# A change to a kernel

A Trainium2 kernel in Tile for eight cores. Each change is traced through the code before it is run; then its result is given, and at the end why.

## The inputs

From the reference program:

~~~python
D_MODEL = 1024
BATCH = 1
SEQ = 256
DEPTH = 1
ATTN_HEADS = 8
ATTN_WIDTH = D_MODEL // 2
ATTN_HEAD_DIM = ATTN_WIDTH // ATTN_HEADS
MLSTM_HEADS = 4
MLSTM_WIDTH = D_MODEL - ATTN_WIDTH
MLSTM_HEAD_DIM = MLSTM_WIDTH // MLSTM_HEADS
IN_COLS = 3 * ATTN_WIDTH + 2 * MLSTM_WIDTH
CONV_WIDTH = 4
MLSTM_CHUNK = 64
MOBA_BLOCK = 256
MOBA_TOPK = 3
MOBA_QCHUNK = 32
D_FF = ((8 * D_MODEL // 3 + 127) // 128) * 128
N_MOD = 9
EPS = 1e-6
kernel_name = 'hymba_moba_mlstm_macaron_adaln'
_first_inputs = setup_float32
_narrow_inputs = setup_float32
~~~

The reference program's inputs, by name, type and shape, before any split over the cores:

~~~text
x: bfloat16 [1, 256, 1024]
c: bfloat16 [1, 1024]
w_ada: bfloat16 [1, 1024, 9216]
b_ada: bfloat16 [1, 9216]
ffn1_norm: bfloat16 [1, 1024]
ffn1_w_gate: bfloat16 [1, 1024, 2816]
ffn1_w_up: bfloat16 [1, 1024, 2816]
ffn1_w_down: bfloat16 [1, 2816, 1024]
mix_norm: bfloat16 [1, 1024]
w_in: bfloat16 [1, 1024, 2560]
conv_w: bfloat16 [1, 4, 512]
conv_b: bfloat16 [1, 512]
w_q_m: bfloat16 [1, 4, 128, 128]
w_k_m: bfloat16 [1, 4, 128, 128]
w_v_m: bfloat16 [1, 4, 128, 128]
w_if: bfloat16 [1, 1536, 8]
b_if: bfloat16 [1, 8]
mlstm_norm: bfloat16 [1, 512]
mlstm_skip: bfloat16 [1, 512]
attn_norm: bfloat16 [1, 512]
w_out: bfloat16 [1, 1024, 1024]
ffn2_norm: bfloat16 [1, 1024]
ffn2_w_gate: bfloat16 [1, 1024, 2816]
ffn2_w_up: bfloat16 [1, 1024, 2816]
ffn2_w_down: bfloat16 [1, 2816, 1024]
final_norm: bfloat16 [1024]
~~~

## The kernel

This version passes the check below.

~~~python
import math
from concourse import bass, mybir
BF = mybir.dt.bfloat16
FH = mybir.dt.float16
F32 = mybir.dt.float32
I32 = mybir.dt.int32
AF = mybir.ActivationFunctionType
ALU = mybir.AluOpType
AX = mybir.AxisListType
ET = mybir.EngineType
ALL = ("core_a", "core_b", "hbm")
HEAD = ("core_a", "core_b")
EPS = 1e-6
PIECES = ((0, 4), (4, 6), (6, 8))
FFN_IN = ((0, 2), (2, 4), (4, 8))
MIX_IN = ((0, 2), (2, 6), (6, 8))
def input_shard_spec():
    return {
        "x": (None, ALL, None),
        "c": (None, ALL),
        "w_ada": (None, ALL, None),
        "ffn1_w_gate": (None, None, ALL),
        "ffn1_w_up": (None, None, ALL),
        "ffn1_w_down": (None, ALL, None),
        "ffn2_w_gate": (None, None, ALL),
        "ffn2_w_up": (None, None, ALL),
        "ffn2_w_down": (None, ALL, None),
        "conv_w": (None, None, HEAD),
        "conv_b": (None, HEAD),
        "w_q_m": (None, HEAD, None, None),
        "w_k_m": (None, HEAD, None, None),
        "w_v_m": (None, HEAD, None, None),
        "w_if": (None, HEAD, None),
        "mlstm_norm": (None, HEAD),
        "mlstm_skip": (None, HEAD),
    }
def kernel(tc, ins, outs):
    nc = tc.nc
    G = [list(range(8))]
    V, S, PE, GP, SP = nc.vector, nc.scalar, nc.tensor, nc.gpsimd, nc.sync
    def after(dma, ev):
        tc.add_manual_dep(dma.ins, ev.ins.name, mybir.DependencyInfo(mybir.DependencyClass.Sync, mybir.DependencyReason.DATA), reason="load order")
    with (
        tc.sbuf_pool(name="sb", bufs=1) as sb,
        tc.psum_pool(name="pa", bufs=8) as pa,
    ):
        def ps(name):
            return pa.tile([128, 512], F32, name=name, tag="a")
        def pst(name, dt=BF):
            return pa.tile([128, 1024], dt, name=name, tag="a")
        def T(name, shape, dt=F32):
            return sb.tile(list(shape), dt, name=name)
        ag1 = T("ag1", [128, 8, 16])
        ag2 = T("ag2", [128, 8, 8])
        ag3 = T("ag3", [128, 8, 16])
        ag4 = T("ag4", [128, 8, 24])
        ag5 = T("ag5", [128, 8, 8])
        h1a = [T(f"h1{a}", [128, 8, 32 * (b - a)], FH) for a, b in FFN_IN]
        r1 = [T(f"r1{i}", [128, 8, 32 * (b - a)], BF) for i, (a, b) in enumerate(PIECES)]
        h2a = [T(f"h2{a}", [128, 8, 32 * (b - a)], FH) for a, b in MIX_IN]
        gr = T("gr", [128, 8, 4])
        mixar = T("mixar", [128, 4, 32], BF)
        mixmr = T("mixmr", [128, 8, 32], BF)
        h3a = [T(f"h3{a}", [128, 8, 32 * (b - a)], BF) for a, b in FFN_IN]
        r2 = [T(f"r2{i}", [128, 8, 32 * (b - a)], BF) for i, (a, b) in enumerate(PIECES)]
        yall = [T(f"yall{h}", [32, 8, 256], BF) for h in "abcd"]
        shared = [ag1, ag2, ag3, ag4, ag5, *h1a, *r1, *h2a, gr, mixar, mixmr, *h3a, *r2, *yall]
        ct = T("ct", [128, 1], BF)
        ada = T("ada", [128, 9216], BF)
        rows = T("rows", [80, 128], BF)
        wg1, wu1, wg2, wu2 = (T(n, [128, 8, 352], BF) for n in ("wg1", "wu1", "wg2", "wu2"))
        wd1, wd2 = (T(n, [128, 3, 1024], BF) for n in ("wd1", "wd2"))
        win = T("win", [128, 8, 448], BF)
        woa = T("woa", [128, 4, 1024], BF)
        wom = T("wom", [128, 4, 1024], BF)
        xown = T("xown", [32, 1024], BF)
        wqkv = T("wqkv", [128, 3, 128], BF)
        rows2 = T("rows2", [31, 128], BF)
        an = T("an", [128, 4], BF)
        wif = T("wif", [128, 3, 8], BF)
        bif = T("bif", [1, 8], BF)
        with (
            tc.collective(replica_groups=G, shared_outs=[t[:] for t in shared], sems=len(shared)) as cc,
            tc.manual_schedule(engines={ET.PE, ET.Activation, ET.DVE, ET.Pool, ET.SP}),
        ):
            sems = dict(zip([id(t) for t in shared], cc.sems))
            def exchange(dst, src, repeat=None, rearrange=None, sizes=None):
                kw = dict(repeat=repeat) if repeat else dict(rearrange=rearrange)
                s = sems[id(dst)]
                n = cc.remote_dma_broadcast_einops(dst[:], src, remote_sem=s, sizes=sizes, **kw)
                cc.wait_inc(s, n, acquire=[dst[:]])
            def allgather(dst, src):
                exchange(dst, src, repeat="R p f -> S p R f")
            def alltoall(dst, src):
                exchange(dst, src, rearrange="R p S f -> S p R f")
            wa = ins["w_ada"][0]
            def ld(dst, src, ev=None, eng=SP):
                d = eng.dma_start(out=dst, in_=src)
                if ev is not None:
                    after(d, ev)
                return d
            def kp(src):
                return src.rearrange("(k p) f -> p k f", p=128)
            def ld_ada(c0, c1, ev=None):
                ld(ada[:, c0 * 128:c1 * 128], wa[:, c0 * 128:c1 * 128], ev)
            def ld_down(dst, src, ev=None):
                ld(dst[:, 0:2, :], kp(src[0][0:256, :]), ev)
                ld(dst[0:96, 2, :], src[0][256:352, :], ev)
            S.preload_act_table_set("natural_log_exp_and_others")
            ld_ada(0, 16)
            ld(ct[:], ins["c"][0].rearrange("(p o) -> p o", o=1), eng=S)
            ld(xown[:], ins["x"][0])
            ld(rows[0:72, :], ins["b_ada"][0].rearrange("(r f) -> r f", f=128), eng=S)
            ld(rows[72:80, :], ins["ffn1_norm"][0].rearrange("(r f) -> r f", f=128), eng=S)
            wgs, wus = kp(ins["ffn1_w_gate"][0]), kp(ins["ffn1_w_up"][0])
            ld(wg1[:, 0:4], wgs[:, 0:4])
            ld(wif[:], ins["w_if"][0].rearrange("(w p) g -> p w g", p=128))
            ld(wu1[:, 0:2], wus[:, 0:2])
            ident = T("ident", [128, 128], BF)
            identh = T("identh", [128, 128], FH)
            identf = T("identf", [128, 128])
            onesb = T("onesb", [128, 128], BF)
            onesf = T("onesf", [128, 256])
            tri = T("tri", [128, 256])
            ntri = T("ntri", [128, 256])
            mask = T("mask", [128, 256], BF)
            maskT = T("maskT", [128, 384], BF)
            xm = T("xm", [128, 260], FH)
            nonesb = T("nonesb", [1, 128], BF)
            trib = T("trib", [128, 256], BF)
            ntrib = T("ntrib", [128, 256], BF)
            vm = T("vm", [128, 2, 129], BF)
            zrow = T("zrow", [1, 256])
            epst = T("epst", [128, 1])
            lneps = T("lneps", [128, 1])
            dummy = T("dummy", [128, 256], BF)
            V.memset(dummy[:], 0.0)
            GP.memset(ident[:], 0.0)
            GP.affine_select(ident[:], ident[:], pattern=[[1, 128]], compare_op=ALU.not_equal, fill=1.0, base=0, channel_multiplier=-1)
            V.memset(epst[:], EPS)
            V.memset(lneps[:], math.log(EPS))
            V.memset(onesb[:], 1.0)
            V.memset(onesf[:], 1.0)
            V.memset(mask[:], 0.0)
            V.memset(maskT[:], 0.0)
            V.memset(xm[:, 0:4], 0.0)
            V.memset(vm[:, :, 128:129], 1.0)
            V.memset(zrow[:], 0.0)
            V.memset(nonesb[:], -1.0)
            V.memset(ntri[:], -1.0)
            GP.affine_select(tri[:], onesf[:], pattern=[[1, 256]], compare_op=ALU.is_ge, fill=0.0, base=0, channel_multiplier=-1)
            GP.affine_select(ntri[:], ntri[:], pattern=[[1, 256]], compare_op=ALU.is_ge, fill=0.0, base=0, channel_multiplier=-1)
            GP.affine_select(mask[:, 128:256], mask[:, 128:256], pattern=[[-1, 128]], compare_op=ALU.is_ge, fill=1e30, base=0, channel_multiplier=1)
            GP.affine_select(maskT[:, 0:128], maskT[:, 0:128], pattern=[[1, 128]], compare_op=ALU.is_ge, fill=-1e30, base=0, channel_multiplier=-1)
            GP.affine_select(maskT[:, 256:384], maskT[:, 256:384], pattern=[[1, 128]], compare_op=ALU.is_ge, fill=-1e30, base=0, channel_multiplier=-1)
            V.tensor_copy(identh[:], ident[:])
            V.tensor_copy(identf[:], ident[:])
            V.tensor_copy(trib[:], tri[:])
            V.tensor_copy(ntrib[:], ntri[:])
            def warm(n):
                p = ps("warm")
                for _ in range(n):
                    PE.matmul(p[:, 0:256], lhsT=dummy[:, 0:128], rhs=dummy[:], start=True, stop=True)
            def rsqrt(nm, src, scale, shape):
                x, y = T(nm + "x", shape), T(nm + "y", shape)
                S.activation(x[:], src, AF.Ln, scale=scale, bias=epst[0:shape[0], :])
                S.activation(y[:], x[:], AF.Exp, scale=-0.5)
                return y
            mods = T("mods", [128, 72])
            cons = T("cons", [128, 80])
            def ada_mm(c0, c1, nm, copy):
                p = ps(nm + "p")
                n = c1 - c0
                for j in range(n):
                    PE.matmul(p[:, j:j + 1], lhsT=ada[:, (c0 + j) * 128:(c0 + j + 1) * 128], rhs=ct[:], start=True, stop=True)
                snd = T(nm + "s", [128, n])
                return copy(snd[:], p[:, 0:n]), snd
            def ada_piece(c0, c1, dst, nm, copy):
                e, snd = ada_mm(c0, c1, nm, copy)
                allgather(dst, snd[:])
                return e
            def ada_red(c0, c1, src, nm):
                t = T(nm + "t", [128, c1 - c0])
                V.tensor_reduce(t[:], src[:].rearrange("p r c -> p c r"), axis=AX.X, op=ALU.add)
                return t
            def ada_add(c0, c1, t):
                V.tensor_tensor(mods[:, c0:c1], t[:], cons[:, c0:c1], ALU.add)
            def ada_sum(c0, c1, src, nm):
                ada_add(c0, c1, ada_red(c0, c1, src, nm))
            def norm_scale(nm, sc_col, norm):
                t = T(nm, [128, 8])
                V.scalar_tensor_tensor(t[:], in0=mods[:, sc_col:sc_col + 8], scalar=1.0, in1=norm, op0=ALU.add, op1=ALU.mult)
                return t
            ss = T("ss", [32, 2])
            junk = T("junk", [32, 1024], BF)
            warm(12)
            S.activation(junk[:, 0:384], xown[:, 0:384], AF.Square, accum_out=ss[:, 0:1])
            V.scalar_tensor_tensor(junk[:, 384:1024], in0=xown[:, 384:1024], scalar=1.0, in1=xown[:, 384:1024], op0=ALU.mult, op1=ALU.mult, accum_out=ss[:, 1:2])
            ev1, ad1s = ada_mm(0, 16, "ad1", S.copy)
            allgather(ag1, ad1s[:])
            ld(wg1[:, 4:8], wgs[:, 4:8], ev1)
            for j, n in enumerate(("w_q_m", "w_k_m", "w_v_m")):
                ld(wqkv[:, j, :], ins[n][0, 0])
            V.tensor_tensor(ss[:, 0:1], ss[:, 0:1], ss[:, 1:2], ALU.add)
            rst = rsqrt("n1", ss[:, 0:1], 1.0 / 1024, [32, 1])
            warm(4)
            tpc = pst("consT")
            PE.transpose(tpc[:, 0:80], rows[:], ident[0:80, 0:80])
            V.tensor_copy(cons[:], tpc[:, 0:80])
            dg1 = T("dg1", [32, 32], FH)
            V.tensor_scalar(dg1[:], identh[0:32, 0:32], rst[:, 0:1], None, op0=ALU.mult)
            warm(4)
            xT = [ps("xTa"), ps("xTb")]
            for k in range(8):
                PE.matmul(xT[k % 2][:, k * 32:(k + 1) * 32], lhsT=xown[:, k * 128:(k + 1) * 128], rhs=dg1[:], start=True, stop=True)
            warm(7)
            ada_sum(0, 16, ag1, "ad1")
            A1 = norm_scale("A1", 8, cons[:, 72:80])
            for q, (a, b) in enumerate(FFN_IN):
                o = T(f"n1h{q}", [128, 32 * (b - a)], FH)
                for k in range(a, b):
                    src = xT[k % 2][:, k * 32:(k + 1) * 32]
                    dst = o[:, (k - a) * 32:(k - a) * 32 + 32]
                    if k % 2 == 0:
                        V.tensor_scalar(dst, src, A1[:, k:k + 1], mods[:, k:k + 1], op0=ALU.mult, op1=ALU.add)
                    else:
                        evh = S.activation(dst, src, AF.Identity, scale=A1[:, k:k + 1], bias=mods[:, k:k + 1])
                allgather(h1a[q], o[:])
            S.preload_act_table_set("silu_and_others")
            ld(wu1[:, 2:4], wus[:, 2:4], evh)
            ld_ada(16, 24, evh)
            ld(wu1[:, 4:8], wus[:, 4:8], evh)
            ld_down(wd1, ins["ffn1_w_down"], evh)
            def chunk(t, pieces, k):
                for q, (a, b) in enumerate(pieces):
                    if a <= k < b:
                        return t[q][:, :, (k - a) * 32:(k - a) * 32 + 32]
            FT = ((0, 128), (128, 128), (256, 96))
            def ffn(nm, rhs, wg, wu, wd, gcol, recv, mid=None, post=None, halves=((0, 8),)):
                act = T(nm + "act", [128, 3, 256], BF)
                sg = T(nm + "sg", [128, 3, 256])
                hg = T(nm + "hg", [128, 8])
                def half_gate():
                    V.tensor_scalar(hg[:], mods[:, gcol:gcol + 8], 1.0, 0.5, op0=ALU.add, op1=ALU.mult)
                pg = [ps(nm + "pg") for _ in FT]
                for a, b in FFN_IN:
                    for i, (f0, fs) in enumerate(FT):
                        for k in range(a, b):
                            PE.matmul(pg[i][0:fs, 0:256], lhsT=wg[:, k, f0:f0 + fs], rhs=rhs(k), start=k == 0, stop=k == 7)
                        if b == 8:
                            S.activation(sg[0:fs, i, :], pg[i][0:fs, 0:256], AF.Silu)
                S.preload_act_table_set("natural_log_exp_and_others")
                pu = {}
                for a, b in halves:
                    for i, (f0, fs) in enumerate(FT):
                        if a == 0:
                            pu[i] = ps(nm + "pu")
                        for k in range(a, b):
                            PE.matmul(pu[i][0:fs, 0:256], lhsT=wu[:, k, f0:f0 + fs], rhs=rhs(k), start=k == 0, stop=k == 7)
                        if a == 0 and i == 1 and mid:
                            mid()
                        if b == 8:
                            V.tensor_tensor(act[0:fs, i, :], sg[0:fs, i, :], pu[i][0:fs, 0:256], ALU.mult)
                            post(i, half_gate)
                part = [T(f"{nm}part{i}", [128, 8, 32 * (b - a)], BF) for i, (a, b) in enumerate(PIECES)]
                pd = {}
                def down(d, i):
                    f0, fs = FT[i]
                    if d not in pd:
                        pd[d] = [ps(nm + "pd") for _ in range(2 if d == 7 else 1)]
                    n = 256 // len(pd[d])
                    for j, p in enumerate(pd[d]):
                        PE.matmul(p[:, 0:n], lhsT=wd[0:fs, i, d * 128:(d + 1) * 128], rhs=act[0:fs, i, j * n:(j + 1) * n], start=i == 0, stop=i == 2)
                for i in range(2):
                    for d in range(3):
                        down(d, i)
                for d in range(3):
                    down(d, 2)
                for q, (a, b) in enumerate(PIECES):
                    for d in range(a, b):
                        if d >= 3:
                            for i in range(3):
                                down(d, i)
                        m = 8 // len(pd[d])
                        for j, p in enumerate(pd[d]):
                            o = part[q][:, j * m:(j + 1) * m, (d - a) * 32:(d - a) * 32 + 32]
                            pv = p[:, 0:32 * m].rearrange("p (s t) -> p s t", t=32)
                            if (d + (j == 0 and m == 4)) % 2:
                                e = V.tensor_scalar(o, pv, hg[:, d:d + 1], None, op0=ALU.mult)
                            else:
                                S.activation(o, pv, AF.Copy, scale=hg[:, d:d + 1])
                    alltoall(recv[q], part[q][:])
                return e
            def recv_sum(p, recv):
                for r in range(8):
                    PE.matmul(p, lhsT=ident[:], rhs=recv[:, r, :], start=False, stop=r == 7, skip_group_check=True)
            def b3(ap, n=4):
                return ap.unsqueeze(2).to_broadcast([128, n, 32])
            def r3(t, n=4):
                return t[:].unsqueeze(1).to_broadcast([128, n, 32])
            def k3(ap):
                return ap.rearrange("p (k t) -> p k t", t=32)
            class Norm:
                def __init__(self, nm):
                    self.nm = nm
                    self.sq = T(nm + "sq", [128, 256], BF)
                    self.u = T(nm + "u", [128, 256])
                    self.p = ps(nm + "ss")
                def square(self, src, a, b):
                    S.activation(self.sq[:, a * 32:b * 32], src, AF.Square)
                def sum(self, a, b):
                    for k in range(a, b):
                        PE.matmul(self.p[:, 0:32], lhsT=onesb[:], rhs=self.sq[:, k * 32:(k + 1) * 32], start=k == 0, stop=k == 7)
                def scale(self, src, A, a, b):
                    V.tensor_tensor(k3(self.u[:, a * 32:b * 32]), k3(src), b3(A[:, a:b], b - a), ALU.mult)
                def finish(self):
                    self.r = rsqrt(self.nm, self.p[:, 0:32], 1.0 / 1024, [128, 32])
            def norm_send(n, dst, pieces, dt, sh=None):
                n.finish()
                S.preload_act_table_set("silu_and_others")
                o = [T(f"{n.nm}h{q}", [128, 32 * (b - a)], dt) for q, (a, b) in enumerate(pieces)]
                def mul(q, out):
                    a, b = pieces[q]
                    return V.tensor_tensor(k3(out), k3(n.u[:, a * 32:b * 32]), r3(n.r, b - a), ALU.mult)
                def add(q):
                    a, b = pieces[q]
                    return V.tensor_tensor(k3(o[q][:]), k3(n.u[:, a * 32:b * 32]), b3(mods[:, sh + a:sh + b], b - a), ALU.add)
                if sh is None:
                    for q in range(3):
                        e = mul(q, o[q][:])
                        allgather(dst[q], o[q][:])
                else:
                    for q in range(2):
                        mul(q, n.u[:, pieces[q][0] * 32:pieces[q][1] * 32])
                    for q in range(2):
                        add(q)
                        allgather(dst[q], o[q][:])
                    mul(2, n.u[:, pieces[2][0] * 32:pieces[2][1] * 32])
                    e = add(2)
                    allgather(dst[2], o[2][:])
                return e
            vec = T("vec", [128, 31])
            diag = T("diag", [128, 4, 128], BF)
            wT = T("wT", [128, 3, 128], BF)
            wif16 = T("wif16", [128, 3, 16], BF)
            b16 = T("b16", [1, 16], BF)
            wgate = T("wgate", [128, 32], BF)
            bgate = T("bgate", [128, 16])
            w16 = wif16[:].rearrange("p w (h d g) -> p w h d g", h=4, d=2)
            wv8 = wif[:].rearrange("p w (g h) -> p w h g", g=2)
            bi16 = b16[:].rearrange("p (h d g) -> p h d g", h=4, d=2)
            bi8 = bif[:].rearrange("p (g h) -> p h g", g=2)
            pid = SP.partition_id()
            wi = kp(ins["w_in"][0])
            def ld_win(c0, n, off, ev=None):
                ld(win[:, :, c0:c0 + n], wi[:, :, bass.ds(off, n)], ev)
            ld(bif[:], ins["b_if"][0:1, :], evh, eng=GP)
            ld(rows2[0:4, :], ins["conv_w"][0], eng=GP)
            ld(rows2[4:5, :], ins["conv_b"][0:1, :], eng=GP)
            ld(rows2[5:6, :], ins["mlstm_skip"][0:1, :], eng=GP)
            ld(rows2[6:7, :], ins["mlstm_norm"][0:1, :], eng=GP)
            for i, n in enumerate(("mix_norm", "ffn2_norm")):
                ld(rows2[7 + 8 * i:15 + 8 * i, :], ins[n][0].rearrange("(r f) -> r f", f=128), eng=GP)
            ld(rows2[23:31, :], ins["final_norm"].rearrange("(r f) -> r f", f=128), eng=GP)
            ld(an[:], ins["attn_norm"][0].rearrange("(q c) -> q c", c=4), eng=GP)
            def f1_mid():
                ev = ada_piece(16, 24, ag2, "ad2", V.tensor_copy)
                ld_ada(24, 40, ev)
                ld_win(0, 128, 1536 + (pid // 2) * 128)
            red2 = []
            def f1_post(i, half_gate):
                if i == 1:
                    red2.append(ada_red(16, 24, ag2, "ad2"))
                if i == 2:
                    ada_add(16, 24, red2[0])
                    half_gate()
            def f2_post(i, half_gate):
                if i == 0:
                    ada_sum(64, 72, ag5, "ad5")
                    half_gate()
            ev2 = ffn("f1", lambda k: chunk(h1a, FFN_IN, k), wg1, wu1, wd1, 16, r1, mid=f1_mid, post=f1_post, halves=((0, 4), (4, 8)))
            ld_win(320, 128, 2048 + (pid // 2) * 128, ev2)
            ld_win(128, 64, pid * 64)
            ada_piece(24, 40, ag3, "ad3", V.tensor_copy)
            tp, tp2 = pst("prep"), pst("prep2")
            PE.transpose(tp2[:, 0:31], rows2[:], ident[0:31, 0:31])
            V.tensor_copy(vec[:], tp2[:, 0:31])
            for d in range(2):
                for w in range(3):
                    V.tensor_copy(w16[:, w, :, d, :], wv8[:, w])
                V.tensor_scalar(bi16[:, :, d, :], bi8, 0.25, None, op0=ALU.mult)
            ada_sum(24, 40, ag3, "ad3")
            A2 = norm_scale("A2", 32, vec[:, 7:15])
            sh2, bsh = T("sh2", [128, 8], FH), T("bsh", [128, 3])
            V.tensor_copy(sh2[:], mods[:, 24:32])
            x1 = T("x1", [128, 256])
            x1p = [ps(f"f1pr{q}")[:, 0:32 * (b - a)] for q, (a, b) in enumerate(PIECES)]
            n2 = Norm("n2")
            for q, (a, b) in enumerate(PIECES):
                for k in range(a, b):
                    PE.matmul(x1p[q][:, (k - a) * 32:(k - a) * 32 + 32], lhsT=xown[:, k * 128:(k + 1) * 128], rhs=ident[0:32, 0:32], start=k == a, stop=False, skip_group_check=True)
            for q, (a, b) in enumerate(PIECES):
                recv_sum(x1p[q], r1[q])
                n2.square(x1p[q], a, b)
                n2.scale(x1p[q], A2, a, b)
            n2.sum(*PIECES[0])
            n2.sum(*PIECES[1])
            for j in range(3):
                PE.transpose(tp[:, j * 128:(j + 1) * 128], wqkv[:, j, :], ident[:])
            n2.sum(*PIECES[2])
            ev3 = norm_send(n2, h2a, MIX_IN, FH)
            ld_win(192, 64, 1024 + pid * 64, ev3)
            ld_win(256, 64, 512 + pid * 64)
            woas = ins["w_out"][0][0:512, :].rearrange("(q c) f -> q c f", c=4)
            ld(woa[:, 0:2], woas[:, 0:2])
            pw = ps("pwc")
            def shift_bias(j, c0):
                for k in range(8):
                    PE.matmul(pw[:, 48 + j:49 + j], lhsT=win[:, k, c0:c0 + 128], rhs=sh2[:, k:k + 1], start=k == 0, stop=k == 7)
            PE.matmul(pw[:, 32:48], lhsT=onesb[0:1, :], rhs=b16[:], start=True, stop=True)
            shift_bias(0, 0)
            warm(14)
            S.copy(bsh[:, 0:1], pw[:, 48:49])
            S.copy(bgate[:], pw[:, 32:48])
            S.copy(wT[:].rearrange("p a b -> p (a b)"), tp[:, 0:384])
            for q, (a, b) in enumerate(PIECES):
                S.copy(x1[:, a * 32:b * 32], x1p[q])
            for j in range(4):
                V.tensor_scalar(diag[:, j, :], ident[:], vec[:, j:j + 1], None, op0=ALU.mult)
            def proj(p, c0, n, ks=range(8)):
                for k in ks:
                    PE.matmul(p[0:n, 0:256], lhsT=win[:, k, c0:c0 + n], rhs=chunk(h2a, MIX_IN, k), start=k == 0, stop=k == 7)
            p_x, p_z, p_c, p_g, p_qv = (ps(n) for n in ("p_x", "p_z", "p_c", "p_g", "p_qv"))
            proj(p_x, 0, 128, range(0, 2))
            proj(p_z, 320, 128, range(0, 2))
            shift_bias(2, 320)
            proj(p_x, 0, 128, range(2, 8))
            S.copy(bsh[:, 2:3], pw[:, 50:51])
            V.tensor_scalar(xm[:, 4:260], p_x[:, 0:256], bsh[:, 0:1], None, op0=ALU.add)
            proj(p_z, 320, 128, range(2, 8))
            PE.matmul(pw[:, 0:16], lhsT=wT[:, 0, :], rhs=wif16[:, 0, :], start=True, stop=False)
            PE.matmul(pw[:, 0:16], lhsT=wT[:, 1, :], rhs=wif16[:, 1, :], start=False, stop=True)
            PE.matmul(pw[:, 16:32], lhsT=wT[:, 2, :], rhs=wif16[:, 2, :], start=True, stop=True)
            S.copy(wgate[:], pw[:, 0:32])
            for j in range(4):
                PE.matmul(p_c[:, 0:256], lhsT=diag[:, j, :], rhs=xm[:, 1 + j:257 + j], start=j == 0, stop=j == 3)
            xc, zs = T("xc", [128, 256], BF), T("zs", [128, 256])
            S.activation(zs[:], p_z[:, 0:256], AF.Silu, bias=bsh[:, 2:3])
            S.activation(xc[:], p_c[:, 0:256], AF.Silu, bias=vec[:, 4:5])
            S.preload_act_table_set("natural_log_exp_and_others")
            for t in range(2):
                PE.matmul(p_g[:, t * 16:(t + 1) * 16], lhsT=xm[:, 4 + t * 128:132 + t * 128], rhs=wgate[:, 16:32], start=t == 0, stop=False, skip_group_check=True)
            shift_bias(1, 128)
            proj(p_qv, 128, 128, range(0, 4))
            for t in range(2):
                PE.matmul(p_g[:, t * 16:(t + 1) * 16], lhsT=xc[:, t * 128:(t + 1) * 128], rhs=wgate[:, 0:16], start=False, stop=t == 1, skip_group_check=True)
            gs = T("gs", [128, 8, 4])
            ev4 = V.tensor_tensor(gs[:].rearrange("p s (t g) -> p t s g", t=2), p_g[:, 0:32].rearrange("p (t s g) -> p t s g", t=2, s=8), bgate[:].rearrange("p (s g) -> p s g", g=2).unsqueeze(1).to_broadcast([128, 2, 8, 2]), ALU.add)
            alltoall(gr, gs[:])
            ld_ada(40, 64, ev4)
            ld(woa[:, 2:4], woas[:, 2:4])
            ld(wom[:], kp(ins["w_out"][0][512:1024, :]), ev4)
            proj(p_qv, 128, 128, range(4, 8))
            qv = T("qv", [128, 256], BF)
            V.tensor_copy(bsh[:, 1:2], pw[:, 49:50])
            p_k, p_m, p_vm, p_W = ps("p_k"), ps("p_m"), ps("p_vm"), ps("p_W")
            kT = T("kT", [64, 256], BF)
            PE.matmul(p_m[:, 0:256], lhsT=wqkv[:, 0, :], rhs=xc[:], start=True, stop=True)
            PE.matmul(p_m[:, 256:512], lhsT=wqkv[:, 1, :], rhs=xc[:], start=True, stop=True)
            proj(p_k, 256, 64, range(0, 4))
            zn, zsn = T("zn", [128, 256], BF), T("zsn", [128, 256], BF)
            GP.tensor_scalar(zsn[:], zs[:], vec[:, 6:7], None, op0=ALU.mult)
            GP.tensor_scalar(zn[:], xc[:], vec[:, 5:6], None, op0=ALU.mult)
            GP.tensor_tensor(zn[:], zn[:], zs[:], ALU.mult)
            g4 = T("g4", [128, 2, 2])
            ab, el, acol = (T(n, [128, 2]) for n in ("ab", "el", "acol"))
            mnh, mnl, elh, ell, ih = (T(n, [128, 2], FH) for n in ("mnh", "mnl", "elh", "ell", "ih"))
            V.tensor_reduce(g4[:].rearrange("p a b -> p (a b)"), gr[:].rearrange("p (r d) f -> p d f r", d=2)[:, 0], axis=AX.X, op=ALU.add)
            fcol, icol = g4[:, :, 1], g4[:, :, 0]
            S.activation(ab[:], fcol, AF.Abs)
            S.activation(ab[:], ab[:], AF.Exp, scale=-1.0)
            S.activation(elh[:], ab[:], AF.Ln, bias=1.0)
            S.activation(el[:], ab[:], AF.Ln, bias=1.0)
            V.tensor_scalar(mnh[:], fcol, 0.0, None, op0=ALU.min)
            V.tensor_copy(ih[:], icol)
            V.tensor_scalar(qv[:], p_qv[:, 0:256], bsh[:, 1:2], None, op0=ALU.add)
            V.scalar_tensor_tensor(mnl[:], in0=fcol, scalar=0.0, in1=mnh[:], op0=ALU.min, op1=ALU.subtract)
            qm, km = T("qm", [128, 256], BF), T("km", [128, 256], BF)
            S.activation(km[:], p_m[:, 256:512], AF.Copy, scale=128.0 ** -0.5)
            S.copy(qm[:], p_m[:, 0:256])
            tz = pst("zsT")
            zsT = T("zsT", [128, 2, 128], BF)
            p_r, p_F = ps("p_r"), ps("p_F")
            p_s = [ps("p_s0"), ps("p_s1")]
            def row(lhsT, rhs, start, stop):
                PE.matmul(p_r[0:1, 0:256], lhsT=lhsT[:, 0:1], rhs=rhs[:, 0:256], start=start, stop=False, skip_group_check=True)
                PE.matmul(p_r[0:1, 128:256], lhsT=lhsT[:, 1:2], rhs=rhs[:, 0:128], start=False, stop=stop, skip_group_check=True)
            def col(m, rhs, start, stop):
                PE.matmul(p_F[:, 0:2], lhsT=m[:, 0:128], rhs=rhs[:], start=start, stop=False, skip_group_check=True)
                PE.matmul(p_F[:, 1:2], lhsT=m[:, 128:256], rhs=rhs[:, 0:1], start=False, stop=stop, skip_group_check=True)
            def score(t):
                n = 128 * (t + 1)
                PE.matmul(p_s[t][:, 0:n], lhsT=ident[:], rhs=mask[:, 256 - n:256], start=True, stop=False)
                PE.matmul(p_s[t][:, 0:n], lhsT=qv[0:64, t * 128:(t + 1) * 128], rhs=kT[:, 0:n], start=False, stop=True)
            mx, rsum = T("mx", [128, 2]), T("rsum", [128, 2])
            prob = T("prob", [128, 2, 256], BF)
            def row_max(t):
                V.tensor_reduce(mx[:, t:t + 1], p_s[t][:, 0:128 * (t + 1)], axis=AX.X, op=ALU.min)
            def softmax_exp(t):
                n = 128 * (t + 1)
                S.activation(prob[:, t, 0:n], p_s[t][:, 0:n], AF.Exp, scale=-1.0, bias=mx[:, t:t + 1], accum_out=rsum[:, t:t + 1])
            dgr = T("dgr", [128, 2, 128], FH)
            row(mnh, ntrib, True, False)
            for t in range(2):
                PE.matmul(p_r[0:1, t * 128:t * 128 + 128], lhsT=ih[:, t:t + 1], rhs=ident[:], start=False, stop=False, skip_group_check=True)
            proj(p_k, 256, 64, range(4, 6))
            row(elh, trib, False, True)
            proj(p_k, 256, 64, range(6, 8))
            for t in range(2):
                PE.matmul(p_vm[:, t * 128:(t + 1) * 128], lhsT=xm[:, 4 + t * 128:132 + t * 128], rhs=wqkv[:, 2, :], start=True, stop=True)
            PE.matmul(p_W[:, 0:384], lhsT=ident[:], rhs=maskT[:], start=True, stop=False, skip_group_check=True)
            V.tensor_tensor(ell[:], el[:], elh[:], ALU.subtract)
            V.tensor_scalar(kT[:], p_k[0:64, 0:256], -0.125, None, op0=ALU.mult)
            col(trib, mnh, True, False)
            col(trib, mnl, False, False)
            col(ntrib, elh, False, False)
            col(ntrib, ell, False, True)
            score(0)
            mrow = T("mrow", [1, 256], BF)
            V.tensor_tensor_scan(mrow[:], p_r[0:1, 0:256], zrow[:], 0.0, ALU.max, ALU.max)
            V.tensor_tensor(acol[:], icol, p_F[:, 0:2], ALU.subtract)
            row_max(0)
            V.tensor_copy(vm[:, :, 0:128], p_vm[:, 0:256].rearrange("p (a b) -> p a b", a=2))
            tv = pst("vT")
            p_ms = ps("p_ms")
            PE.matmul(p_W[:, 0:256], lhsT=nonesb[:], rhs=mrow[:], start=False, stop=False, skip_group_check=True)
            PE.matmul(p_W[:, 256:384], lhsT=nonesb[:], rhs=mrow[:, 128:256], start=False, stop=True, skip_group_check=True)
            PE.matmul(p_ms[:, 0:256], lhsT=km[:, 0:128], rhs=qm[:], start=True, stop=True)
            PE.matmul(p_ms[:, 256:384], lhsT=km[:, 128:256], rhs=qm[:, 128:256], start=True, stop=True)
            score(1)
            for t in range(2):
                PE.matmul(p_F[:, t:t + 1], lhsT=mrow[:, t * 128:t * 128 + 128], rhs=onesb[0:1, 0:1], start=False, stop=True, skip_group_check=True)
            for t in range(2):
                PE.transpose(tv[:, t * 64:(t + 1) * 64], qv[64:128, t * 128:(t + 1) * 128], ident[64:128, 64:128])
            for t in range(2):
                PE.transpose(tz[:, t * 128:(t + 1) * 128], zsn[:, t * 128:(t + 1) * 128], ident[:])
            v = T("v", [128, 2, 64], BF)
            W, em2 = T("W", [128, 384]), T("em2", [128, 2])
            S.activation(W[:, 0:256], p_W[:, 0:256], AF.Exp, bias=acol[:, 0:1])
            S.activation(W[:, 256:384], p_W[:, 256:384], AF.Exp, bias=acol[:, 1:2])
            softmax_exp(0)
            sT = T("sT", [128, 384], BF)
            V.tensor_tensor(sT[:, 0:256], p_ms[:, 0:256], W[:, 0:256], ALU.mult)
            V.tensor_tensor(sT[:, 256:384], p_ms[:, 256:384], W[:, 256:384], ALU.mult)
            row_max(1)
            softmax_exp(1)
            S.activation(em2[:], p_F[:, 0:2], AF.Exp, scale=-2.0, bias=lneps[:])
            V.tensor_copy(zsT[:].rearrange("p a b -> p (a b)"), tz[:, 0:256])
            V.reciprocal(rsum[:, 0:1], rsum[:, 0:1])
            GP.tensor_scalar(dgr[:, 0, :], identh[:], rsum[:, 0:1], None, op0=ALU.mult)
            p_n = [ps("p_n0"), ps("p_n1")]
            PE.matmul(p_n[0][:, 0:129], lhsT=sT[:, 0:128], rhs=vm[:, 0, :], start=True, stop=True)
            PE.matmul(p_n[1][:, 0:129], lhsT=sT[:, 128:256], rhs=vm[:, 0, :], start=True, stop=False)
            PE.matmul(p_n[1][:, 0:129], lhsT=sT[:, 256:384], rhs=vm[:, 1, :], start=False, stop=True)
            p_ad = ps("ad4p")
            st6, mv, d2, dsq = T("st6", [128, 2, 6]), T("mv", [128, 2, 2]), T("d2", [128, 2]), T("dsq", [128, 2])
            def ad4(a, b):
                for j in range(a, b):
                    PE.matmul(p_ad[:, j:j + 1], lhsT=ada[:, (40 + j) * 128:(41 + j) * 128], rhs=ct[:], start=True, stop=True)
            ad4(0, 20)
            V.bn_stats(st6[:, 0, :], p_n[0][:, 0:128])
            V.tensor_copy(v[:].rearrange("p a b -> p (a b)"), tv[:, 0:128])
            V.reciprocal(rsum[:, 1:2], rsum[:, 1:2])
            V.bn_stats(st6[:, 1, :], p_n[1][:, 0:128])
            V.tensor_scalar(dgr[:, 1, :], identh[:], rsum[:, 1:2], None, op0=ALU.mult)
            tpp = ps("probT")
            PE.matmul(tpp[:, 0:128], lhsT=prob[:, 0, 0:128], rhs=dgr[:, 0, :], start=True, stop=True)
            PE.matmul(tpp[:, 128:256], lhsT=prob[:, 1, 0:128], rhs=dgr[:, 1, :], start=True, stop=True)
            PE.matmul(tpp[:, 256:384], lhsT=prob[:, 1, 128:256], rhs=dgr[:, 1, :], start=True, stop=True)
            ad4(20, 24)
            for t in range(2):
                S.activation(dsq[:, t:t + 1], p_n[t][:, 128:129], AF.Square, scale=EPS ** 0.5)
            for t in range(2):
                V.bn_aggr(mv[:, t, :], st6[:, t, :])
            for t in range(2):
                V.scalar_tensor_tensor(d2[:, t:t + 1], in0=dsq[:, t:t + 1], scalar=em2[:, t:t + 1], in1=mv[:, t, 1:2], op0=ALU.max, op1=ALU.add)
            prT = T("prT", [128, 384], BF)
            S.copy(prT[:], tpp[:, 0:384])
            lnl, rl = T("lnl", [128, 2]), T("rl", [128, 2])
            S.activation(lnl[:], d2[:], AF.Ln)
            S.activation(rl[:], lnl[:], AF.Exp, scale=-0.5)
            ad4s = T("ad4s", [128, 24])
            S.copy(ad4s[:], p_ad[:, 0:24])
            allgather(ag4, ad4s[:])
            nz = T("nz", [128, 2, 128])
            for t in range(2):
                V.scalar_tensor_tensor(nz[:, t, :], in0=p_n[t][:, 0:128], scalar=mv[:, t, 0:1], in1=zsT[:, t, :], op0=ALU.subtract, op1=ALU.mult)
            p_o = ps("p_o")
            PE.matmul(p_o[0:64, 0:256], lhsT=v[:, 0, :], rhs=prT[:, 0:256], start=True, stop=False)
            PE.matmul(p_o[0:64, 128:256], lhsT=v[:, 1, :], rhs=prT[:, 256:384], start=False, stop=True)
            hn = T("hn", [128, 2, 128], BF)
            mixa, mixm = T("mixa", [64, 256], BF), T("mixm", [128, 256], BF)
            S.copy(mixa[:], p_o[0:64, 0:256])
            exchange(mixar, mixa[:].rearrange("p (s t) -> p s t", s=8), rearrange="R (p c) S f -> S (R p) c f", sizes=dict(c=4))
            tpn = [ps("hnT0"), ps("hnT1")]
            for t in range(2):
                PE.matmul(tpn[t][:, 0:128], lhsT=ident[:], rhs=zn[:, t * 128:t * 128 + 128], start=True, stop=False)
            for t in range(2):
                V.tensor_scalar(hn[:, t, :], nz[:, t, :], rl[:, t:t + 1], None, op0=ALU.mult)
            for t in range(2):
                PE.matmul(tpn[t][:, 0:128], lhsT=hn[:, t, :], rhs=ident[:], start=False, stop=True)
            V.tensor_copy(mixm[:, 0:128], tpn[0][:, 0:128])
            ev5 = S.copy(mixm[:, 128:256], tpn[1][:, 0:128])
            alltoall(mixmr, mixm[:].rearrange("p (s t) -> p s t", s=8))
            ld_ada(64, 72, ev5)
            ld(wg2[:], kp(ins["ffn2_w_gate"][0]), ev5)
            ld(wu2[:], kp(ins["ffn2_w_up"][0]), ev5)
            oan = T("oan", [128, 4, 32], BF)
            sqa = T("sqa", [128, 128], BF)
            V.tensor_tensor(oan[:], mixar[:], an[:].unsqueeze(2).to_broadcast([128, 4, 32]), ALU.mult)
            S.activation(k3(sqa[:]), mixar[:], AF.Square)
            ada_sum(40, 64, ag4, "ad4")
            g2p = T("g2p", [128, 8])
            V.tensor_scalar(g2p[:], mods[:, 40:48], 1.0, None, op0=ALU.add)
            A3 = norm_scale("A3", 56, vec[:, 15:23])
            p_a = ps("p_a")
            p_wa = [ps("p_wa0"), ps("p_wa1")]
            p_wm = [ps("p_wm0"), ps("p_wm1")]
            pre, x2 = T("pre", [128, 256]), T("x2", [128, 256])
            sl = [slice(0, 128), slice(128, 256)]
            def w_att(h):
                for d in range(4 * h, 4 * h + 4):
                    o = (d % 4) * 32
                    for c in range(4):
                        PE.matmul(p_wa[h][:, o:o + 32], lhsT=woa[:, c, d * 128:(d + 1) * 128], rhs=oan[:, c, :], start=c == 0, stop=c == 3)
            def w_mem(h):
                for d in range(4 * h, 4 * h + 4):
                    o = (d % 4) * 32
                    for r in range(4):
                        PE.matmul(p_wm[h][:, o:o + 32], lhsT=wom[:, r, d * 128:(d + 1) * 128], rhs=mixmr[:, 2 * r, :], start=r == 0, stop=r == 3)
            for c in range(4):
                PE.matmul(p_a[:, 0:32], lhsT=onesb[:], rhs=sqa[:, c * 32:(c + 1) * 32], start=c == 0, stop=c == 3)
            w_att(0)
            w_att(1)
            ra = rsqrt("na", p_a[:, 0:32], 1.0 / 512, [128, 32])
            for h in range(2):
                V.tensor_tensor(k3(pre[:, sl[h]]), k3(p_wa[h][:, 0:128]), r3(ra), ALU.mult)
            w_mem(0)
            w_mem(1)
            n3 = Norm("n3")
            y0, y1 = T("y0", [128, 128]), T("y1", [128, 128])
            for d in range(4):
                S.activation(y0[:, d * 32:d * 32 + 32], p_wm[0][:, d * 32:d * 32 + 32], AF.Copy, scale=g2p[:, d:d + 1])
            _, ad5s = ada_mm(64, 72, "ad5", S.copy)
            for h in range(2):
                V.tensor_tensor(k3(pre[:, sl[h]]), k3(pre[:, sl[h]]), b3(g2p[:, h * 4:h * 4 + 4]), ALU.mult)
            V.tensor_tensor(pre[:], pre[:], x1[:], ALU.add)
            V.tensor_tensor(x2[:, sl[0]], pre[:, sl[0]], y0[:], ALU.add)
            n3.square(x2[:, sl[0]], 0, 4)
            V.tensor_tensor(k3(y1[:]), k3(p_wm[1][:, 0:128]), b3(g2p[:, 4:8]), ALU.mult)
            n3.scale(x2[:, sl[0]], A3, 0, 4)
            V.tensor_tensor(x2[:, sl[1]], pre[:, sl[1]], y1[:], ALU.add)
            n3.square(x2[:, sl[1]], 4, 8)
            n3.scale(x2[:, sl[1]], A3, 4, 8)
            n3.sum(0, 4)
            warm(2)
            n3.sum(4, 8)
            ev7 = norm_send(n3, h3a, FFN_IN, BF, 48)
            allgather(ag5, ad5s[:])
            warm(12)
            ld_down(wd2, ins["ffn2_w_down"], ev7)
            ffn("f2", lambda k: chunk(h3a, FFN_IN, k), wg2, wu2, wd2, 64, r2, post=f2_post)
            sq = T("sq", [128, 256], BF)
            u = T("u", [128, 256], BF)
            p_t = ps("p_t")
            tp = [pst("yTa"), pst("yTb")]
            def fin_sum(a, b):
                for k in range(a, b):
                    PE.matmul(p_t[0:32, 0:1], lhsT=sq[:, k * 32:(k + 1) * 32], rhs=onesb[:, 0:1], start=k == 0, stop=k == 7)
            def fin_tr(a, b):
                for k in range(a, b):
                    PE.transpose(tp[k // 4][0:32, (k % 4) * 128:(k % 4) * 128 + 128], u[:, k * 32:(k + 1) * 32], ident[:])
            pf = [ps(f"f2p{q}") for q in range(len(PIECES))]
            for q, (a, b) in enumerate(PIECES):
                PE.matmul(pf[q][:, 0:32 * (b - a)], lhsT=identf[:], rhs=x2[:, a * 32:b * 32], start=True, stop=False, skip_group_check=True)
            for q, (a, b) in enumerate(PIECES):
                w = 32 * (b - a)
                sl = slice(a * 32, b * 32)
                p = pf[q]
                recv_sum(p[:, 0:w], r2[q])
                S.activation(sq[:, sl], p[:, 0:w], AF.Square)
                V.tensor_tensor(k3(u[:, sl]), k3(p[:, 0:w]), b3(vec[:, 23 + a:23 + b], b - a), ALU.mult)
            fin_sum(*PIECES[0])
            fin_sum(*PIECES[1])
            fin_tr(*PIECES[0])
            fin_sum(*PIECES[-1])
            fin_tr(*PIECES[1])
            fin_tr(*PIECES[2])
            rf = rsqrt("nf", p_t[0:32, 0:1], 1.0 / 1024, [32, 1])
            yt = [T(f"yt{h}", [32, 256], BF) for h in range(4)]
            for h in (0, 2, 1, 3):
                src = tp[h // 2][0:32, (h % 2) * 256:(h % 2) * 256 + 256]
                if h < 2:
                    V.tensor_scalar(yt[h][:], src, rf[:, 0:1], None, op0=ALU.mult)
                else:
                    S.activation(yt[h][:], src, AF.Copy, scale=rf[:, 0:1])
                allgather(yall[h], yt[h][:])
            for h in (0, 2, 1, 3):
                SP.dma_start(out=outs[0][0][:, h * 256:(h + 1) * 256].rearrange("(r p) f -> p r f", p=32), in_=yall[h][:])
~~~

## The check

Each version is built for the chip and then run in the instruction-level simulator with its race detector on. The run must end, and the outputs must be finite and agree with the reference within bounds. A version can fail by a data race, a semaphore race, a deadlock, NaN or inf, wrong values, a read of memory that it has not written, or a refusal by the build. The simulator fills memory that was never written with NaN and refuses most reads of bytes that still belong to an earlier tile. Tile gives a tile its slot at its first write; tiles of one tag take their slots in the order in which the code first writes them, while other ready work may be reordered; a deadlock over slots is found when the kernel is built.

## Change 1, to the kernel above

~~~diff
--- before.py
+++ after.py
@@ -412,7 +412,7 @@
             ld_win(192, 64, 1024 + pid * 64, ev3)
             ld_win(256, 64, 512 + pid * 64)
             woas = ins["w_out"][0][0:512, :].rearrange("(q c) f -> q c f", c=4)
-            ld(woa[:, 0:2], woas[:, 0:2])
+            ld(woa[:, 0:3], woas[:, 0:3])
             pw = ps("pwc")
             def shift_bias(j, c0):
                 for k in range(8):
@@ -458,7 +458,7 @@
             ev4 = V.tensor_tensor(gs[:].rearrange("p s (t g) -> p t s g", t=2), p_g[:, 0:32].rearrange("p (t s g) -> p t s g", t=2, s=8), bgate[:].rearrange("p (s g) -> p s g", g=2).unsqueeze(1).to_broadcast([128, 2, 8, 2]), ALU.add)
             alltoall(gr, gs[:])
             ld_ada(40, 64, ev4)
-            ld(woa[:, 2:4], woas[:, 2:4])
+            ld(woa[:, 3:4], woas[:, 3:4])
             ld(wom[:], kp(ins["w_out"][0][512:1024, :]), ev4)
             proj(p_qv, 128, 128, range(4, 8))
             qv = T("qv", [128, 256], BF)
@@ -510,33 +510,32 @@
                 n = 128 * (t + 1)
                 S.activation(prob[:, t, 0:n], p_s[t][:, 0:n], AF.Exp, scale=-1.0, bias=mx[:, t:t + 1], accum_out=rsum[:, t:t + 1])
             dgr = T("dgr", [128, 2, 128], FH)
+            for t in range(2):
+                PE.matmul(p_vm[:, t * 128:(t + 1) * 128], lhsT=xm[:, 4 + t * 128:132 + t * 128], rhs=wqkv[:, 2, :], start=True, stop=True)
             row(mnh, ntrib, True, False)
             for t in range(2):
                 PE.matmul(p_r[0:1, t * 128:t * 128 + 128], lhsT=ih[:, t:t + 1], rhs=ident[:], start=False, stop=False, skip_group_check=True)
-            proj(p_k, 256, 64, range(4, 6))
+            PE.matmul(p_W[:, 0:384], lhsT=ident[:], rhs=maskT[:], start=True, stop=False, skip_group_check=True)
             row(elh, trib, False, True)
-            proj(p_k, 256, 64, range(6, 8))
-            for t in range(2):
-                PE.matmul(p_vm[:, t * 128:(t + 1) * 128], lhsT=xm[:, 4 + t * 128:132 + t * 128], rhs=wqkv[:, 2, :], start=True, stop=True)
-            PE.matmul(p_W[:, 0:384], lhsT=ident[:], rhs=maskT[:], start=True, stop=False, skip_group_check=True)
             V.tensor_tensor(ell[:], el[:], elh[:], ALU.subtract)
-            V.tensor_scalar(kT[:], p_k[0:64, 0:256], -0.125, None, op0=ALU.mult)
             col(trib, mnh, True, False)
             col(trib, mnl, False, False)
             col(ntrib, elh, False, False)
             col(ntrib, ell, False, True)
-            score(0)
+            proj(p_k, 256, 64, range(4, 8))
+            S.activation(kT[:], p_k[0:64, 0:256], AF.Copy, scale=-0.125)
+            p_ms = ps("p_ms")
+            PE.matmul(p_ms[:, 0:256], lhsT=km[:, 0:128], rhs=qm[:], start=True, stop=True)
+            PE.matmul(p_ms[:, 256:384], lhsT=km[:, 128:256], rhs=qm[:, 128:256], start=True, stop=True)
             mrow = T("mrow", [1, 256], BF)
             V.tensor_tensor_scan(mrow[:], p_r[0:1, 0:256], zrow[:], 0.0, ALU.max, ALU.max)
             V.tensor_tensor(acol[:], icol, p_F[:, 0:2], ALU.subtract)
+            V.tensor_copy(vm[:, :, 0:128], p_vm[:, 0:256].rearrange("p (a b) -> p a b", a=2))
             row_max(0)
-            V.tensor_copy(vm[:, :, 0:128], p_vm[:, 0:256].rearrange("p (a b) -> p a b", a=2))
             tv = pst("vT")
-            p_ms = ps("p_ms")
             PE.matmul(p_W[:, 0:256], lhsT=nonesb[:], rhs=mrow[:], start=False, stop=False, skip_group_check=True)
             PE.matmul(p_W[:, 256:384], lhsT=nonesb[:], rhs=mrow[:, 128:256], start=False, stop=True, skip_group_check=True)
-            PE.matmul(p_ms[:, 0:256], lhsT=km[:, 0:128], rhs=qm[:], start=True, stop=True)
-            PE.matmul(p_ms[:, 256:384], lhsT=km[:, 128:256], rhs=qm[:, 128:256], start=True, stop=True)
+            score(0)
             score(1)
             for t in range(2):
                 PE.matmul(p_F[:, t:t + 1], lhsT=mrow[:, t * 128:t * 128 + 128], rhs=onesb[0:1, 0:1], start=False, stop=True, skip_group_check=True)
~~~

### Trace

1. Hunks in order.
   - The early `woa` load widens from chunks `0:2` to `0:3`.
   - The later `woa` load shrinks from `2:4` to `3:4`.
   - The mLSTM/attention hunk moves PE work. `p_vm` goes ahead of `row(mnh, ...)`, the `p_W` mask matmul goes between the row groups, and `proj(p_k, ...)` becomes one call for k 4..7 after `col`.
   - `kT` moves from `V.tensor_scalar` to `S.activation`, and the `p_ms` matmuls move up.
   - The `vm` copy goes ahead of `row_max(0)`, and `score(0)` moves from before `mrow` to just before `score(1)`. All PSUM tiles here carry tag "a" with bufs=8.

2. Loads. `woa[:, 0:3]` plus `woa[:, 3:4]` covers chunks 0,1,2,3 once each. The source `woas` is `(q c) f -> q c f` with c=4, so the slices match in shape. The only reader is `w_att`, much later. No buffer grows. Closed by the two adjoining slices.

3. `p_vm` moved up. It reads `xm[:, 4+128t : 132+128t]` (t=0: 4..131, t=1: 132..259), written by `V.tensor_scalar(xm[:, 4:260], ...)` earlier, and `wqkv[:, 2, :]`, loaded long before. Its reader, the `vm` copy, still follows. Closed.

4. `p_k` accumulation. k 0..3 are issued after `p_m`, with start at k=0. Now k 4..7 come in one call, with stop at k=7. Does another matmul with start=True clear the partial sum in between? `p_vm`, `p_r`, `p_W` and `p_F` are separate tiles, and each `ps` tile is 512 fp32, a whole 2 KiB bank. The Trainium skill's PSUM page limits the clear to the bank holding the output, so the `p_k` sum survives.

5. `kT` on ScalarE: `S.activation(kT[:], p_k[0:64, 0:256], AF.Copy, scale=-0.125)`. ScalarE may read PSUM, the output is bf16 in SBUF, both operands cover 64 partitions, and the scale is an immediate. The value is the same -0.125·k. It follows `proj` in the code. Legal.

6. `p_ms` moved up. It reads `km` and `qm`, written by `S.activation(km[:], ...)` and `S.copy(qm[:], ...)` above. Slots: first writes now run `p_vm`, `p_r`, `p_W`, `p_F`, `p_ms`, then `p_s0`, `p_s1`, `tv`, `tz`. Around `p_ms` the live tiles are `p_k`, `p_vm`, `p_r`, `p_W`, `p_F` and `p_ms`, six of eight. `p_m` is released by `km`/`qm`. `p_s0` and `p_s1` make eight, and `tv` can follow once `kT`, `mrow` or the `vm` copy frees a bank. No slot cycle from these.

7. `score(0)` against `row_max(0)`. After the change the code reads, in order:
   - `V.tensor_tensor(acol[:], ...)`
   - `V.tensor_copy(vm[:, :, 0:128], ...)`
   - `row_max(0)`
   - `tv = pst("vT")`
   - two matmuls into `p_W`
   - `score(0)`, `score(1)`

   Question: who writes `p_s[0]` before `row_max(0)` reads it? `row_max(0)` is `V.tensor_reduce(mx[:, 0:1], p_s[0][:, 0:128], ..., op=ALU.min)`. The tile comes from `p_s = [ps("p_s0"), ps("p_s1")]`, a call that writes nothing. Every matmul into `p_s[t]` is inside `score(t)`, and the old `score(0)` line before `mrow` is removed. The defs `score` and `row_max` run only when called.

8. Does dependency tracking repair it? Dependencies follow the access history as the code is traced. The read at `row_max(0)` has no prior writer, so no read-after-write edge to `score(0)` arises. The later `score(0)` gets at most a write-after-read edge behind the reduce. DVE is also in the `manual_schedule` set. The tile takes its slot at its first write, so at the read it owns no written bytes. The bank content is NaN or an earlier tile's data. This holds on every schedule.

9. Remaining places. `softmax_exp(0)` comes after `score(0)` but uses the bad `mx[:, 0:1]` as bias, so values would be wrong too if the run reached it. `score(1)`, then `row_max(1)`, then `softmax_exp(1)` keep their order. `vm` is written before the `p_n` matmuls. `mrow` is written before the `p_W` finishers. `acol` reads `p_F` after all four `col` calls and before the `mrow` column matmuls add to it.

10. Weighing. The one fault is certain: `row_max(0)` reduces `p_s[0]` before any line writes it. The later effects (wrong bias, NaN in `prob`) only follow from it. A builder objection to a tile read without a slot, or a scheduling deadlock, is the lesser alternative. The forecast is a refused read of an unwritten tile.

Verdict before the run: it reads memory that it has not written, or goes out of bounds (chance of passing: 3 in 100).

### Result

The version read memory that it had not written, or went out of bounds.

~~~text
concourse.bass_interp.WorkerFailure: Worker process crashed during simulation: 2 (exit code 1), 3 (exit code 1), 4 (exit code 1), 5 (exit code 1), 6 (exit code 1), 7 (exit code 1)
Worker 2 raised RuntimeError: Attempt to read data for psum tensor p_s0_742 (id: 46) accessed memory that's potentially conflicting with
- p_qv_631 (line 48, id: 38)
(The other workers' errors are in this exception's `raised`, and on stderr.)
~~~

## Trying a fix

Steps 7 and 8 found it. The message's psum tensor `p_s0_742` (id 46) is `p_s[0]`, read by `row_max(0)` before `score(0)`; its bytes still belong to `p_qv_631` (line 48, id 38). The reduce must follow its producer; `row_max(1)` already does.

~~~diff
--- before.py
+++ after.py
@@ -532,9 +532,9 @@
             V.tensor_tensor(acol[:], icol, p_F[:, 0:2], ALU.subtract)
             V.tensor_copy(vm[:, :, 0:128], p_vm[:, 0:256].rearrange("p (a b) -> p a b", a=2))
-            row_max(0)
             tv = pst("vT")
             PE.matmul(p_W[:, 0:256], lhsT=nonesb[:], rhs=mrow[:], start=False, stop=False, skip_group_check=True)
             PE.matmul(p_W[:, 256:384], lhsT=nonesb[:], rhs=mrow[:, 128:256], start=False, stop=True, skip_group_check=True)
             score(0)
+            row_max(0)
             score(1)
             for t in range(2):
~~~

The reduce now follows both matmuls of `score(0)`, so it waits for them and reads 128 written columns. `score(0)` needs `kT` and a bank that `p_qv` or `p_m` has already freed, neither held by `row_max(0)`. At most eight banks are live then, and `p_r`, `p_vm` and `p_k` have their readers earlier. A later slot cycle or a hidden fault among the moved matmuls remains possible, but the recount shows none. Chance of passing: 93 in 100.

The patched version passed the check.

The run confirms that the read-before-write at `row_max(0)` was the fault, and that the slots suffice with the reduce after `score(0)`. It does not test any hunk of the change alone, and the patched version was not run on a chip. The patch cures the fault: the reduce waits for the matmuls that write its input, and the rest of the change stands. Nothing else needs mending, as `row_max(1)` already follows `score(1)`.

## Why change 1 failed

Within one tile, an access gets a data wait only on accesses traced before it; `ps("p_s0")` writes nothing, so a reduce traced ahead of `score(0)` has no writer to wait for. A tile also takes its slot only at its first write, so at that read the bank still belonged to `p_qv`. Before the change, `score(0)` stood ahead of `mrow`, and so ahead of the reduce.

On a chip (not run) the reduce would also take its minimum over another tile's data, since the order comes from the code. Softmax divides by `rsum`, so a finite wrong shift cancels in exact arithmetic. Whether outputs suffer depends on overflow, underflow and the fp16 `dgr`, which no run shows.

The trace in hindsight. The forecast was right, by the right cause. Steps 7 and 8 decided it, and the patched version, which moves only the reduce, bears them out.

Two steps are false. Step 9 says of the bad bias "so values would be wrong too". The bias is `mx` in `exp(-s + mx)`, and `dgr` multiplies by the reciprocal of `rsum` from the same exponentials, so a finite wrong `mx` cancels apart from range and rounding. Wrong values do not follow from it. Step 6 says that `p_s0` and `p_s1` "make eight" live tiles, which is too many: the `p_W` matmuls that read `mrow` stand before `score(0)` on the same engine, so the scan has already released `p_r`, and `score(0)` itself reads `kT`, so `p_k` is released before `score(1)`. The overcount errs on the safe side and leaves the step's conclusion standing.

The recounted figures hold: `xm` columns 4..131 and 132..259, four `woa` chunks once each, at most six tiles live at `p_ms`.

The first result settles step 10's lesser alternatives: the build ended and simulation began, so neither a builder objection nor a slot deadlock came first.

To carry over. When a change moves reads or writes of a tile, directly or inside helpers such as `score` and `row_max`, list for each tile the writes that each read needs and see that they stand before it in code order; a tile allocated earlier but not yet written gives its reader nothing to wait for.
